# A change to a kernel

A Trainium2 kernel in raw Bass. Each change is traced through the code before it is run; then its result is given, and at the end why.

## The inputs

From the reference program:

~~~python
D_MODEL = 2048
BATCH = 1
SEQ = 256
DEPTH = 1
DEC_BATCH = 8
DEC_SEQ = 8
PAST_LEN = 256
PAGE_SIZE = 128
HEAD_DIM = 128
N_HEADS = D_MODEL // HEAD_DIM
N_ATT_HEADS = N_HEADS // 2
N_GDN_HEADS = N_HEADS - N_ATT_HEADS
W_ATT = N_ATT_HEADS * HEAD_DIM
W_GDN = N_GDN_HEADS * HEAD_DIM
D_IN = 3 * W_ATT + 4 * W_GDN + 2 * N_GDN_HEADS
MOBA_BLOCK = 256
MOBA_TOP_K = 3
Q_CHUNK = 16
GDN_CONV = 4
GDN_CHUNK = 64
D_FF = 256 * ((8 * D_MODEL // 3 + 255) // 256)
FFN_CONV = 3
NUM_BUCKETS = 32
MAX_DISTANCE = 128
EPS = 1e-6
NEG = -1e30
kernel_name = 'hymba_gdn_moba_convffn_step'
_drawn_inputs = setup_inputs
def setup_inputs(seed: int = 0) -> dict:
    key = jax.random.key(seed)
    ks = jax.random.split(key, 24)
    f32 = jnp.float32
    n_pages = PAST_LEN // PAGE_SIZE
    n_pool = (5 * DEC_BATCH * n_pages + 3) // 4
    def nrm(k, shape, s):
        return jax.random.normal(k, shape, f32) * s
    page_table = jax.random.permutation(ks[4], n_pool)[:DEC_BATCH * n_pages].reshape(DEC_BATCH, n_pages).astype(jnp.int32)
    dt = jnp.exp(jax.random.uniform(ks[12], (DEPTH, N_GDN_HEADS), f32, math.log(1e-3), math.log(1e-1)))
    return {
        'x_prompt': nrm(ks[0], (BATCH, SEQ, D_MODEL), 1.0),
        'x_sample': nrm(ks[1], (DEC_BATCH, DEC_SEQ, D_MODEL), 1.0),
        'cache_k': nrm(ks[2], (DEPTH, n_pool, PAGE_SIZE, N_ATT_HEADS, HEAD_DIM), 1.0),
        'cache_v': nrm(ks[3], (DEPTH, n_pool, PAGE_SIZE, N_ATT_HEADS, HEAD_DIM), 1.0),
        'page_table': page_table,
        'state_gdn': nrm(ks[5], (DEPTH, DEC_BATCH, N_GDN_HEADS, HEAD_DIM, HEAD_DIM), 0.1),
        'state_gdn_conv': nrm(ks[6], (DEPTH, DEC_BATCH, GDN_CONV - 1, 3 * W_GDN), 1.0),
        'state_ffn_conv': nrm(ks[7], (DEPTH, DEC_BATCH, FFN_CONV - 1, 2 * D_FF), 1.0),
        'rms_mix_w': 1.0 + nrm(ks[8], (DEPTH, D_MODEL), 0.02),
        'w_in': nrm(ks[9], (DEPTH, D_MODEL, D_IN), D_MODEL ** -0.5),
        'gdn_conv_w': nrm(ks[10], (DEPTH, GDN_CONV, 3 * W_GDN), GDN_CONV ** -0.5),
        'gdn_a_log': jnp.log(jax.random.uniform(ks[11], (DEPTH, N_GDN_HEADS), f32, 1.0, 16.0)),
        'gdn_dt_bias': dt + jnp.log(-jnp.expm1(-dt)),
        'gdn_norm_w': 1.0 + nrm(ks[13], (DEPTH, HEAD_DIM), 0.02),
        'w_out': nrm(ks[14], (DEPTH, D_MODEL, D_MODEL), D_MODEL ** -0.5),
        'rms_ffn_w': 1.0 + nrm(ks[15], (DEPTH, D_MODEL), 0.02),
        'w_up': nrm(ks[16], (DEPTH, D_MODEL, 2 * D_FF), D_MODEL ** -0.5),
        'ffn_conv_w': nrm(ks[17], (DEPTH, FFN_CONV, 2 * D_FF), FFN_CONV ** -0.5),
        'ffn_conv_b': nrm(ks[18], (DEPTH, 2 * D_FF), 0.02),
        'w_down': nrm(ks[19], (DEPTH, D_FF, D_MODEL), D_FF ** -0.5),
        'rel_bias': nrm(ks[20], (NUM_BUCKETS, N_ATT_HEADS), 0.5),
        'final_norm_w': 1.0 + nrm(ks[21], (D_MODEL,), 0.02),
    }
def setup_inputs(seed=0):
    import zlib
    import numpy as np
    out = dict(_drawn_inputs(seed))
    spreads = {}
    factors = {'gdn_norm_w': 6.364, 'rms_ffn_w': 2.745, 'ffn_conv_b': 4.121, 'final_norm_w': 2.765}
    for name, (base, spread) in spreads.items():
        noise = np.random.default_rng([zlib.crc32(name.encode()), seed]).standard_normal(out[name].shape)
        drawn = base * np.exp(spread * noise) if base else spread * noise
        out[name] = jnp.asarray(drawn.astype(out[name].dtype))
    for name, factor in factors.items():
        out[name] = (out[name] * factor).astype(out[name].dtype)
    return out
~~~

## The kernel

This version passes the check below. Parts that the changes do not touch are left out, as marked.

~~~python
import math
import numpy as np
import concourse.bass as bass
from concourse import mybir
F32 = mybir.dt.float32
F32R = mybir.dt.float32r
I32 = mybir.dt.int32
ACT = mybir.ActivationFunctionType
ALU = mybir.AluOpType
AX = mybir.AxisListType
P = 128
DM = 2048
KT = DM // P
SEQ, DB, DT = 256, 8, 8
NS = DB * DT
TOK = SEQ + NS
# ... lines 17 to 28 left out
BLK = 32
LEVELS = [1, 2, 4, 8, 16]
CONST_COLS = {}
def constants():
# ... lines 33 to 54 left out
    for s in LEVELS:
        parts[f"lev{s}"] = (rb // (2 * s) == cb // (2 * s)) & (rb // s != cb // s) & (rb < cb)
# ... lines 57 to 73 left out
UP_ROWS = (0, 2, 3, 1)
# ... lines 75 to 98 left out
    return [("P", "xt", t, q) for t in range(3)]
def setup_steps():
    s = [("V", "init")] + quarter_turns(0) + [("P", "rows")] + quarter_turns(1)
    for q in range(4):
        s += [("A", "xr", 0, q), ("V", "xr", 1, q)] + ([] if q else [("V", "rows")]) + [("A", "xr", 2, q), ("A", "xh", 0, q), ("V", "xl", 0, q), ("A", "xh", 1, q),
              ("V", "xl", 1, q)]
    return s
def row_root_steps(t):
    return [("A", "sq", t), ("V", "ms", t), ("G", "rs", t)]
def late_setup_steps():
    return [("P", "prev"), ("A", "prev"), ("P", "rb"), ("A", "rb"), ("G", "rbout")]
ROOT_AT = 6
LATE = {0: 3, 1: 1}
def end_chunk(n):
    name, p = PAIRS[n]
    return FIRST[name] + 4 * p + 3 + LATE.get(n, 0)
def scalar_steps():
    return [("P", "ab"), ("V", "ab"), ("P", "abt"), ("V", "sc1"), ("A", "sc2"), ("V", "sc3"), ("P", "cum"),
            ("V", "sc4"), ("A", "sc5")]
STATE_HEADS = (1, 2, 3, 0)
STATE_SLOTS = (1, 2, 0, 1)
def decay_steps(k):
    return [("V", "gt", *k), ("P", "cg", *k), ("V", "dm", *k), ("A", "de", *k), ("V", "dc", *k)]
def gdn_steps(g):
    decay = decay_steps((g, 0))
    s = decay[:1] + [("A", "qs", g, 0), ("P", "nr", g, 0), ("V", "ss", g, 0), ("G", "rn", g, 0)] + decay[1:]
    tail = []
    for u in (0, 1, 2):
        k, nxt = (g, u), (g, u + 1)
# ... lines 128 to 142 stand in the diff
            beside[4] += decay[:1]
            beside[8] = decay[1:4]
            beside[16] = decay[4:]
        if u == 0:
# ... lines 147 to 152 stand in the diff
        for l in unit_levels(u):
            s += [("P", "pl", *k, l)] + (tail[1:2] if l == turn_at else []) + [("A", "pl", *k, l)] + (states.pop(0) if states else [])
            if u < 2 and l != unit_levels(u)[-1]:
                s += [("G", "mk", *k, 2 * l)]
            s += (tail[2:] if l == turn_at else []) + [("P", "dx", *k, l), ("V", "dx", *k, l)] + (states.pop(0) if states else [])
            s += beside.get(l, [])
        s += [x for part in states for x in part]
        if u < 2:
            s += [("G", "xd", *k), ("P", "ph", *k), ("A", "ph", *k), ("P", "dh", *k), ("V", "dh", *k),
                  ("P", "pf", *k), ("V", "dg", *k), ("A", "pf", *k), ("P", "df", *k), ("V", "df", *k)]
        if u == 1:
            s += [("P", "ks", *k), ("V", "ks", *k)]
        if u == 2:
            s += [("V", "ks", *k)]
        s += [("P", "u", *k), ("A", "u", *k), ("P", "os", *k)] + ([("A", "uh", g), ("V", "ul", g)] if u == 2 else []) + [("A", "o", *k)]
        if u < 2:
            s += [("V", "st", *k)]
            if u == 1:
                s += [("G", "so", g, 4)]
        s += ([("V", "oc", *k)] if u else []) + [("A", "oq", *k)]
        if u == 2:
            s += [("V", "um", g, 0)]
        s += [("V", "o1", *k), ("G", "or", *k)]
# ... lines 176 to 185 stand in the diff
    s = [("G", "pk", g, 0), ("G", "pk", g, 1)]
    s = s + [("G", "hk", g)] if g else [("G", "hk", g)] + s
    s += [("V", "hk", g), ("P", "hb", g), ("V", "hb", g)]
    for t in range(3):
        s += [("P", "kv", g, t), ("A", "kv", g, t), ("G", "kv", g, t)]
    s += [("G", "pv", g, 2), ("G", "pv", g, 0), ("G", "pv", g, 1), ("G", "pv", g, 3)]
    s += [("P", "S", g, 0), ("V", "S", g, 0), ("A", "E", g, 0)]
    for h in range(4):
        if h < 3:
            s += [("P", "S", g, h + 1), ("V", "S", g, h + 1)]
        s += [("V", "N", g, h), ("P", "T", g, h), ("A", "T", g, h)] + ([("A", "E", g, h + 1)] if h < 3 else [])
        s += [("P", "O", g, h), ("A", "O", g, h)]
    s += [("P", "kt", g, 0), ("G", "qz", g), ("A", "kt", g, 0), ("V", "kt", g, 0), ("V", "qz", g, 0)]
    soft = []
    for q in range(2):
        for b in range(4 * q, 4 * q + 4):
            s += [("P", "SS", g, b)]
            if b < DB - 2:
                s += [("G", "pk", g, b + 2)]
            s += soft[:1]
            if b < DB - 1:
                s += [("P", "kt", g, b + 1)] + soft[1:3] + [("A", "kt", g, b + 1), ("V", "kt", g, b + 1)]
            soft = soft[3:]
            if b == 3:
                s += [("V", "SS", g, 0), ("V", "qz", g, 1), ("A", "SE", g, 0), ("V", "SN", g, 0)]
                soft = [("P", "PT", g, 0), ("A", "PT", g, 0), None,
                        ("P", "PV", g, 0), ("A", "PV", g, 0), None,
                        ("P", "OT", g, 0), ("A", "OT", g, 0), None]
# ... lines 214 to 224 left out
LENGTH = {
    "P": {"nr": 5, "cg": 5, "kk": 12, "tk": 6, "tv": 6, "pl": 6, "dx": 6, "ph": 4, "dh": 6, "pf": 5, "df": 5, "u": 9,
          "os": 20, "ot": 6, "gs": 7,
          "ks": 9, "us": 6, "sh": 11, "kv": 12, "S": 11, "O": 12, "kt": 10, "hb": 6, "SS": 6, "PT": 4, "PV": 16, "OT": 2, "ab": 30},
    "A": {"th": 20, "uh": 20, "sc2": 25, "sc5": 24, "ab": 10, "qs": 10, "pl": 8, "o": 10, "oq": 0, "kv": 16, "E": 14, "SE": 9, "gs": 10, "kt": 8, "PT": 9, "fp": 22},
    "V": {"sc1": 11, "sc3": 50, "sc4": 15, "ss": 0, "gt": 0, "dm": 10, "dc": 0, "kk": 20, "kq": 9, "tk": 0, "bv": 0,
          "o2": 0, "oz": 0, "dx": 10, "dh": 4, "df": 4, "dg": 6, "ks": 8, "st": 0, "oc": 10, "o1": 0, "um": 16, "tl": 12, "ul": 12, "us": 28, "hk": 8,
          "S": 16, "N": 9, "SS": 15, "SN": 7, "kt": 8, "hb": 12, "qz": 3},
    "G": {"rn": 0, "or": 0, "so": 0, "si": 0, "s2": 0, "gs": 0, "zm": 0, "zv": 0, "kv": 0, "pk": 0, "pv": 0, "hk": 110, "mk": 9, "sd": 0, "xd": 0, "qz": 0},
# ... lines 234 to 240 left out
def gdn_first(x, start):
    if x[2:4] in ((0, 0), (1, 0)):
        if x[1] in ("qs", "nr", "gt", "kk"):
# ... lines 244 to 247 left out
def schedule():
# ... lines 249 to 274 left out
    for c in range(NC1):
        for r in range(PARTS):
# ... lines 277 to 293 left out
            for until, last in ((FIRST["a0"] + 3, ("G", "so", 0, 3)), (FIRST["a1"] + 3, ("G", "so", 1, 3)),
# ... lines 295 to 309 left out
TRANSFERS = {"rbcopy", "si", "s2", "so", "gs", "hk", "kv", "pk", "pv"}
# ... lines 311 to 324 left out
def before_group(g):
    return ("V", "us", 0, 3) if g else ("A", "rb")
# ... lines 327 to 336 left out
def build(nc, I, O):
# ... lines 338 to 374 left out
    tk = m.put("tok_k", [P, 4, P])
# ... lines 376 to 386 left out
    S = m.put("state", [P, 4, P])
    xc = m.put("inv_blocks", [P, 4, BLK])
    xtc = m.put("inv_t_blocks", [P, 4, BLK])
    atc = m.put("a_t_blocks", [P, 4, BLK])
    pc = m.put("prod_blocks", [P, 4, BLK])
    lev = m.put("a_t_levels", [P, 4, 4, BLK])
# ... lines 393 to 401 left out
    tks = nc.alloc_sbuf_tensor_at("tok_k_stack", [P, 2, 4, P], F32R, offset=qn_at)
# ... lines 403 to 457 left out
    psB = nc.alloc_psum_tensor("ps_small", [P, 4, 512], F32)
    b0, b1, b2, b3 = (psB[:, i, :] for i in range(4))
    def C(name, n=P, m_=None):
        at, width = CONST_COLS[name]
        return cst[0:n, at:at + (width if m_ is None else m_)]
    cols = {}
    at = 0
    for name, n in (("ssx", 3), ("rsx", 3), ("mh", 8), ("dtb", 8), ("alog", 8), ("ab", 48), ("sa", 24), ("sb", 24),
                    ("beta", 24), ("g", 24), ("cg", 24), ("eg", 24), ("kd", 24), ("eglP", 16), ("eglS", 64),
                    ("eq", 12), ("kx", 12), ("kr", 12), ("cc", 12), ("kc", 12), ("ng", 24), ("hf", 4), ("so", 4), ("ro", 4), ("gm", 64), ("nkd", 24), ("rb", 8), ("tmp", 24), ("ghi", 24), ("glo", 24)):
# ... lines 468 to 475 left out
    def blocks_mask():
        return over_heads(C("blocks"), 4).rearrange("p h (b c) -> p h b c", b=4)
    def over_free(ap, count):
        return ap.unsqueeze(2).broadcast_to([ap.shape[0], ap.shape[1], count])
    def over_heads(ap, count):
        return ap.unsqueeze(1).broadcast_to([ap.shape[0], count, ap.shape[1]])
# ... lines 482 to 495 left out
    done = {"P": sem("pe_step"), "V": sem("dve_step"), "A": sem("act_step"), "G": sem("pool_step")}
    link_sem = {"V": sem("dve_link"), "A": sem("act_link"), "G": sem("pool_link")}
# ... lines 498 to 510 left out
    fin = {k: sem("fin_" + k) for k in ("sq", "sqs", "ss", "ms", "mt", "mr", "r", "w", "t", "ev", "half", "x7", "y0", "y1", "out", "nt", "ne", "no")}
# ... lines 512 to 516 left out
    def after(e, *key):
        e.wait_ge(done[key[0]], TALLY[key])
    def of_sample(name, u, lo, hi):
        return small[NS:2 * NS, cols[name][0] + lo:cols[name][0] + hi] if u == 2 else sm(name, unit(u)[0], lo, hi)
    def out_rows(u):
        return slice(NS, 2 * NS) if u == 2 else slice(0, P)
# ... lines 523 to 526 left out
    def y_rows(t, q):
        return slice(0, P) if t < 2 else slice(0, NS) if q < 2 else slice(NS, P)
# ... lines 529 to 545 left out
    def unit(u):
        return (P, u * P) if u < 2 else (NS, SEQ)
# ... lines 548 to 559 left out
    with block:
        @block.sync
        def _(sp):
# ... lines 563 to 566 left out
            def x_quarter(q):
# ... lines 568 to 571 left out
                sp.dma_start(xraw[0:NS, 2, cols_], sample[:, cols_]).then_inc(x_in[q], 16)
# ... lines 573 to 585 left out
            def up_source(i, q):
                pp_, kind, kq = q // 8, (q // 4) % 2, UP_ROWS[q % 4]
                rows = w_up[kq * CQ * P:(kq + 1) * CQ * P, :].rearrange("(k p) n -> p k n", p=P)
# ... lines 589 to 610 left out
            for ready, count, out, tile_ in (
# ... lines 612 to 615 left out
                    ("y0", 3, samples[:, 0:1024], yo[0:NS, 2, 0:1024]),
                    ("y0", 4, samples[:, 1024:2048], yo[NS:P, 2, 0:1024])):
# ... lines 618 to 621 left out
        def _(act):
            def finish(ins):
                ins.then_inc(done["A"], 1)
# ... lines 625 to 662 left out
            def step(x):
# ... lines 664 to 740 left out
                elif name == "th":
                    g = k[0]
                    after(act, "V", "tk", g, 2)
                    after(act, "P", "cg", g, 2)
                    for i, rows in ((0, low32), (1, next32)):
                        act.activation(tks[rows, i], tk[rows], ACT.Copy)
                    for i, rows in ((0, low32), (1, next32)):
                        ins = act.activation(tks[NS:NS + 32, i], tk[rows], ACT.Copy)
# ... lines 749 to 770 left out
                elif name == "kv":
# ... lines 772 to 774 left out
                    if g == 0 and t == 0:
                        after(act, "V", "us", 1, 3)
# ... lines 777 to 806 left out
                elif name == "PT":
# ... lines 808 to 811 left out
                    finish(act.activation(po[0:NS, :], b3[0:NS, 256:384], ACT.Copy))
# ... lines 813 to 837 left out
                elif name == "fp":
                    r = k[0]
                    after(act, "P", "fp", r)
                    finish(act.activation(pF[:, :, 4 * r:4 * r + 4].rearrange("p f j -> p j f"),
                                          psB[:, r % 2, 0:4 * 88].rearrange("p (j f) -> p j f", j=4), ACT.Copy))
# ... lines 843 to 943 left out
            for d in range(3, 8):
# ... lines 945 to 948 left out
                elif d == 4:
                    new_rows_out(4)
                    act.activation(sm("so", P, 0, 4), C("ones", P, 4), ACT.Sqrt)
# ... lines 952 to 972 left out
        def _(dve):
            def finish(ins):
                ins.then_inc(done["V"], 1)
            def chain(ins):
                link(dve, "V", ins)
            def tt(out, a_, b_, op):
                return dve.tensor_tensor(out, a_, b_, op)
# ... lines 980 to 982 left out
            def evac(n):
                name, p = PAIRS[n]
                bank = 2 * (n % 2)
# ... lines 986 to 992 left out
                two = psA[:, bank:bank + 2, 0:TOK]
                if name[0] == "a":
                    if p == 0:
                        after(dve, "V", "us", g, 3)
                        after(dve, "V", "oz", g, 2)
                        after(dve, "P", "us", g, 3)
                    tt(reg[g][:, kind * 4 + h:kind * 4 + h + 2, :], two, over_heads(root1, 2), ALU.mult).then_inc(evac_done, 1)
                elif kind == 3:
                    tt(zz[:, g * 4 + h:g * 4 + h + 2, :], two, over_heads(root1, 2), ALU.mult).then_inc(z_done, 1)
                else:
# ... lines 1003 to 1006 left out
                    tt(ue[:, :, 3:3 + SEQ], two[:, :, 0:SEQ], over_heads(root1[:, 0:SEQ], 2), ALU.mult)
# ... lines 1008 to 1025 left out
            def add_pair(m_):
# ... lines 1027 to 1029 left out
                bank = 2 * (n % 2)
                k0 = 2 * out_pair(name, p)
                x = xres[:, k0:k0 + 2, :]
                tt(x, psA[:, bank:bank + 2, 0:TOK], x, ALU.add).then_inc(add_done, 1)
# ... lines 1034 to 1042 left out
            def step(x):
# ... lines 1044 to 1056 left out
                elif name == "di":
                    after(dve, "G", "rs", 2)
                    for t in range(3):
                        n, c0 = unit(t)
                        ins = dve.tensor_scalar(diag[0:n, c0:c0 + n], C("ident", n, n), sm("rsx", n, t, t + 1), None, ALU.mult)
                    finish(ins)
                elif name == "root":
                    after(dve, "P", "root")
                    after(dve, "P", "rb")
                    dve.tensor_copy(ones_r[:, :], C("ones"))
# ... lines 1067 to 1088 left out
                elif name == "sc1":
# ... lines 1090 to 1092 left out
                    chain(dve.tensor_copy(sm("ab", NS, 32, 48), b1[0:NS, 32:48]))
                    chain(tt(sm("sa").rearrange("p (u h) -> p u h", u=3),
                             sm("ab").rearrange("p (u c) -> p u c", u=3)[:, :, 0:8], over_heads(sm("dtb"), 3), ALU.add))
                    finish(dve.scalar_tensor_tensor(out=sm("sb"), in0=sm("sa"), scalar=-1.0, in1=sm("sa"),
                                                    op0=ALU.mult, op1=ALU.max))
                elif name == "sc3":
# ... lines 1099 to 1101 left out
                    chain(dve.scalar_tensor_tensor(out=sm("g").rearrange("p (u h) -> p u h", u=3),
                                                   in0=sm("sa").rearrange("p (u h) -> p u h", u=3), scalar=-1.0,
                                                   in1=over_heads(sm("alog"), 3), op0=ALU.mult, op1=ALU.mult))
                    dve.tensor_copy(sm("ghi").bitcast(F32R), sm("g"))
                    chain(dve.tensor_scalar(sm("tmp"), sm("tmp"), 1.0, None, ALU.add))
                    tt(sm("glo"), sm("g"), sm("ghi"), ALU.subtract)
                    dve.reciprocal(sm("beta"), sm("tmp"))
                    finish(tt(sm("gm", NS).rearrange("p (h b) -> p h b", h=8), over_free(sm("g", NS, 16, 24), DB),
                              over_heads(C("batch", NS), 8), ALU.mult))
                elif name == "sc4":
                    after(dve, "P", "cum")
                    dve.tensor_copy(sm("cg", P, 0, 16), b2[:, 0:16])
                    chain(dve.tensor_copy(sm("cg", P, 16, 24), b2[:, 16:24]))
                    tt(sm("nkd", P, 0, 16), b2[:, 24:40], sm("cg", P, 0, 16), ALU.subtract)
                    finish(tt(sm("nkd", NS, 16, 24), b2[0:NS, 40:48], sm("cg", NS, 16, 24), ALU.subtract))
                elif name == "ss":
                    g, u = k
                    n, _ = unit(u)
                    after(dve, "P", "nr", g, u)
                    bank, rows = (b3 if u else b0), out_rows(u)
                    cc, kx = of_unit("cc", n, u), of_unit("kx", n, u)
                    dve.tensor_scalar(small[rows, cols["eq"][0] + 4 * u:cols["eq"][0] + 4 * u + 4], bank[rows, 0:4],
                                      EPS, EPS * P, ALU.add, ALU.mult)
                    chain(dve.tensor_scalar(kx, bank[0:n, 4:8], EPS, None, ALU.add))
                    chain(dve.reciprocal(cc, kx))
                    chain(tt(cc, cc, per_head("beta", n, u, g), ALU.mult))
                    finish(tt(of_unit("kc", n, u), cc, per_head("kd", n, u, g), ALU.mult))
                elif name == "tk":
                    g, u = k
# ... lines 1131 to 1136 stand in the diff
                    after(dve, "P", "tv", g, u)
                    after(dve, "G", "rn", g, u)
                    if u or g:
                        after(dve, "P", "ot", *((g, u - 1) if u else (0, 2)))
                    finish(tt(bv[0:n, :, :], heads(b2[0:n], P), over_free(of_unit("kr", n, u), P), ALU.mult))
                elif name == "gt":
                    g, u = k
                    n, _ = unit(u)
                    if u == 0:
                        after(dve, *before_group(g))
                    upto = over_heads(C("upto" if u < 2 else "upto8", n, n), 4)
                    hi, lo = gates(u)
                    tt(hi[0:n, :, 0:n], upto, over_free(per_head("ghi", n, u, g), n), ALU.mult)
                    finish(tt(lo[0:n, :, 0:n], upto, over_free(per_head("glo", n, u, g), n), ALU.mult))
                elif name == "dm":
                    g, u = k
                    n, _ = unit(u)
                    d_ = decay(u)[0:n, :, 0:n]
                    after(dve, "P", "cg", g, u)
                    chain(tt(d_, heads(b3[0:n], n), over_free(per_head("cg", n, u, g), n), ALU.subtract))
                    finish(dve.scalar_tensor_tensor(out=d_, in0=d_, scalar=0.0,
                                                    in1=over_heads(C("negP" if u < 2 else "neg8", n, n), 4),
                                                    op0=ALU.min, op1=ALU.add))
                elif name == "dc":
                    g, u = k
                    n, _ = unit(u)
                    d_ = decay(u)[0:n, :, 0:n]
                    after(dve, "A", "de", g, u)
                    finish(tt(d_, d_, over_free(of_unit("cc", n, u), n), ALU.mult))
                elif name == "kk":
                    g, u = k
                    n, _ = unit(u)
                    after(dve, "P", "kk", g, u)
                    after(dve, "V", "dc", g, u)
                    for r in range(0, n, BLK):
                        d = slice(r, r + BLK)
                        ins = tt(atc[d], heads(b1[d], n)[:, :, d], decay(u)[d, :, d], ALU.mult)
                    chain(ins)
                    chain(tt(pc[0:n], atc[0:n], over_heads(C("lev1", n), 4), ALU.mult))
                    chain(tt(xtc[0:n], over_heads(C("identB", n), 4), pc[0:n], ALU.subtract))
                    finish(blocks_turn(xc, xtc, n))
                elif name == "kq":
# ... lines 1179 to 1225 left out
                elif name == "st":
# ... lines 1227 to 1236 left out
                elif name == "o1":
# ... lines 1238 to 1240 left out
                    chain(dve.tensor_reduce(of_sample("so", u, 0, 4), pp[rows, :, :], AX.X, ALU.add))
                    finish(dve.scalar_tensor_tensor(out=of_sample("ro", u, 0, 4), in0=of_sample("so", u, 0, 4), scalar=1.0 / P,
# ... lines 1243 to 1256 left out
                elif name == "tl":
                    g = k[0]
                    after(dve, "A", "th", g)
                    tt(tks[next32, 0], tk[low32], tks[low32, 0].bitcast(F32), ALU.subtract)
                    finish(tt(tks[low32, 1], tk[next32], tks[next32, 1].bitcast(F32), ALU.subtract))
                elif name == "ul":
                    g = k[0]
                    after(dve, "A", "uh", g)
                    for i, rows in ((0, low32), (1, next32)):
                        ins = tt(us_[i][NS:NS + 32], ub[rows], us_[i][rows].bitcast(F32), ALU.subtract)
                    finish(ins)
                elif name == "um":
                    g, h = k
                    if h == 0:
                        after(dve, "A", "o", g, 2)
                        after(dve, "V", "ul", g)
                    else:
                        after(dve, "P", "us", g, h - 1)
                    for i in range(2):
                        ins = tt(ums[0:NS + 32, i], over_heads(us_[i][0:NS + 32, STATE_HEADS[h], :].bitcast(F32), 4),
                                 over_free(C("batch4", NS + 32), P), ALU.mult)
                    finish(ins)
                elif name == "us":
                    g, h = k
                    after(dve, "P", "us", g, h)
                    st_ = state(STATE_SLOTS[h])
                    if h < 3:
                        after(dve, "G", "sd", g, h)
                    else:
# ... lines 1286 to 1292 stand in the diff
                    dve.wait_ge(hk_in, 16 * (g + 1))
                    finish(tt(bm[:, :, P:2 * P], bm[:, :, P:2 * P], over_heads(C("causal"), 4), ALU.add))
                elif name == "hb":
                    g = k[0]
                    after(dve, "P", "hb", g)
                    if g == 0:
                        dve.memset(bs[:, 2 * P:2 * P + 32], NEG)
                        dve.memset(bs[:, 2 * P + 64:], NEG)
                    dve.tensor_copy(bs[:, 0:P], b2[:, 0:1].broadcast_to([P, P]))
                    dve.tensor_copy(bs[:, P:2 * P], b2[:, 0:P])
                    win = bs[:, 2 * P + 32:2 * P + 64].rearrange("p (j s) -> p j s", j=4)
                    chain(tt(win, over_heads(b2[:, P:P + DT], 4), over_free(C("own"), DT), ALU.mult))
                    finish(tt(win, win, over_free(C("ownneg"), DT), ALU.add))
                elif name == "S":
                    g, h = k
                    after(dve, "P", "S", g, h)
                    s_ = sc[:, h % 2]
                    b_ = psB[:, h % 2, :]
                    if h == 0:
                        after(dve, "V", "hk", g)
                    dve.scalar_tensor_tensor(out=s_[:, 0:256], in0=b_[:, 0:256], scalar=SCALE, in1=bm[:, h, :],
                                             op0=ALU.mult, op1=ALU.add)
                    chain(dve.scalar_tensor_tensor(out=s_[:, 256:384], in0=b_[:, 256:384], scalar=SCALE,
                                                   in1=bm[:, h, P:2 * P], op0=ALU.mult, op1=ALU.add))
                    dve.tensor_reduce(ast[:, h % 2, 0:1], s_[:, 0:256], AX.X, ALU.max, negate=True)
                    finish(dve.tensor_reduce(ast[:, h % 2, 1:2], s_[:, 256:384], AX.X, ALU.max, negate=True))
                elif name == "N":
                    g, h = k
                    s_ = sc[:, h % 2]
# ... lines 1322 to 1336 left out
                elif name == "SS":
# ... lines 1338 to 1343 left out
                    chain(dve.scalar_tensor_tensor(out=sc[:, q, 256:TOK], in0=b2[:, 256:TOK], scalar=SCALE,
                                                   in1=bs[:, o_:o_ + NS], op0=ALU.mult, op1=ALU.add))
# ... lines 1346 to 1400 left out
            def f_evac(blk, r):
# ... lines 1402 to 1406 left out
                tt(fue[:, kind, :, 2:2 + SEQ], two[:, :, 0:SEQ], over_heads(rs2[:, 0:SEQ], 2), ALU.mult)
# ... lines 1408 to 1451 left out
            def f_add(blk, d):
                dve.wait_ge(mm_done, down_start(blk) + d + 1)
                x = xres[:, 2 * d:2 * d + 2, :]
                bank = 2 * (d % 2)
                tt(x, psB[:, bank:bank + 2, 0:TOK], x, ALU.add).then_inc(f["add"], 1)
# ... lines 1457 to 1512 left out
            for j in range(2):
# ... lines 1514 to 1517 left out
                tt(xres[:, 14 + j, :], psB[:, 2 + j, 0:TOK], xres[:, 14 + j, :], ALU.add).then_inc(fin["x7"], 1)
# ... lines 1519 to 1521 left out
            dve.wait_ge(fin["ss"], 1)
# ... lines 1523 to 1532 left out
            every, low, high = slice(0, P), slice(0, NS), slice(NS, P)
# ... lines 1534 to 1542 left out
        def _(pe):
            def finish(ins):
                ins.then_inc(done["P"], 1)
# ... lines 1546 to 1562 left out
            def project(c):
# ... lines 1564 to 1580 left out
                bank = 2 * (n % 2)
# ... lines 1582 to 1584 left out
                products(c, c % RING, psA[:, bank:bank + 2, :], k0, q == 0, q == per - 1, hi_, lo_, lambda r: quarter(c, r))
# ... lines 1586 to 1589 left out
            def turn(out, in_, n):
                return pe.transpose(out, in_, C("ident", n, n))
            def sum_squares():
                pe.wait_ge(sqs2, 7)
                pe.matmul(b3[:, 0:TOK], C("ones"), rs2[:, :], start=True, stop=False)
                pe.wait_ge(sq2, 8)
                for j in range(2):
                    ins = pe.matmul(b3[:, 0:TOK], C("ones"), sqb[:, 1, j, :], start=False, stop=j == 1)
                ins.then_inc(ssq2, 1)
            def step(x):
# ... lines 1600 to 1611 left out
                elif name == "rb":
                    pe.wait_ge(consts_in, 16)
                    pe.wait_ge(rows_in, 16 * NROWS)
                    finish(pe.matmul(b3[0:NH, 0:3 * P], sm("rb", NBK), C("bucket", NBK), start=True, stop=True))
# ... lines 1616 to 1624 left out
                elif name == "root":
                    after(pe, "V", "di")
                    for t in range(3):
                        n, c0 = unit(t)
                        ins = pe.matmul(b0[:, c0:c0 + n], C("ones", n, P), diag[0:n, c0:c0 + n], start=True, stop=True)
# ... lines 1630 to 1638 left out
                elif name == "abt":
                    after(pe, "V", "ab")
                    after(pe, "A", "prev")
                    for u in range(3):
                        n, c0 = unit(u)
                        ins = pe.matmul(b1[0:n, 16 * u:16 * u + 16], abT[:, c0:c0 + n], C("four16"), start=True, stop=True)
                    finish(ins)
                elif name == "cum":
                    after(pe, "V", "sc3")
                    for u in range(2):
                        gg = sm("g", P, 8 * u, 8 * u + 8)
                        pe.matmul(b2[:, 8 * u:8 * u + 8], C("upto"), gg, start=True, stop=True)
                        pe.matmul(b2[:, 24 + 8 * u:32 + 8 * u], C("ones"), gg, start=True, stop=True)
                    gg = sm("g", NS, 16, 24)
                    for rows in (slice(0, NS), slice(NS, P)):
                        pe.matmul(b2[rows, 16:24], C("upto8", NS, NS), gg, start=True, stop=True)
                    pe.matmul(b2[0:NS, 40:48], C("same8", NS, NS), gg, start=True, stop=True)
                    finish(pe.matmul(b2[:, 64:128], C("ones", NS), sm("gm", NS), start=True, stop=True))
                elif name == "nr":
# ... lines 1658 to 1662 left out
                    else:
                        after(pe, *(("V", "dm", g, 0) if u == 1 else ("V", "st", g, 0)))
                    bank, rows = (b3 if u else b0), out_rows(u)
                    for h in range(4):
                        pe.matmul(bank[rows, h:h + 1], qn[:, h, 0:n], C("ones", P, 1), start=True, stop=True)
                        ins = pe.matmul(bank[0:n, 4 + h:5 + h], kb[:, h, 0:n], C("ones", P, 1), start=True, stop=True)
                    finish(ins)
                elif name in ("tk", "tv"):
                    g, u = k
                    n, c0 = unit(u)
                    if name == "tk":
                        after(pe, "V", "kq", g, u)
                    else:
                        pe.wait_ge(silu_done, 6 * g + 6)
                        after(pe, "V", "tk", g, u)
                    for h in range(4):
                        ins = turn(b2[0:n, h * P:(h + 1) * P], reg[g][:, (4 if name == "tk" else 8) + h, c0:c0 + n], P)
                    finish(ins)
                elif name == "cg":
                    g, u = k
                    n = unit(u)[0]
                    after(pe, "V", "gt", *k)
                    if u:
                        after(pe, "V", "ss", g, u)
                        if u == 2:
                            after(pe, "V", "oz", g, 0)
                    elif g:
                        after(pe, "V", "oz", 0, 2)
                    ones = ones_r[0:n, :]
                    hi, lo = gates(u)
                    pe.matmul(heads(b3, n), ones, hi[0:n, :, 0:n], start=True, stop=False)
                    finish(pe.matmul(heads(b3, n), ones, lo[0:n, :, 0:n], start=False, stop=True))
                elif name == "kk":
                    g, u = k
                    n, c0 = unit(u)
                    pe.wait_ge(silu_done, 6 * g + 4)
                    after(pe, *(("A", "o", g, u - 1) if u else before_group(g)))
                    for h in range(4):
                        kT_ = reg[g][:, 4 + h, c0:c0 + n]
                        pe.matmul(b1[0:n, h * n:(h + 1) * n], kT_, kT_, start=True, stop=True)
                        ins = pe.matmul(b2[0:n, h * n:(h + 1) * n], kT_, reg[g][:, h, c0:c0 + n], start=True, stop=True)
                    finish(ins)
# ... lines 1705 to 1711 stand in the diff
                            after(pe, *(("V", "oc", g, 1) if u == 2 else ("A", "pf", g, 0)))
                    else:
                        after(pe, "V", "dx", g, u, l // 2)
                    for h in range(4):
                        for r in range(0, n, BLK):
                            d = slice(r, r + BLK)
                            ins = pe.matmul(heads(b0[d], BLK)[:, h], lev[d, LEVELS.index(l) - 1, h, :], xc[d, h, :], start=True, stop=True)
                    finish(ins)
                elif name == "dx":
                    n = unit(k[1])[0]
                    after(pe, "A", "pl", *k)
                    if k[2] == 2:
                        after(pe, "V", "kq", *k[0:2])
                    for h in range(4):
                        for r in range(0, n, BLK):
                            d = slice(r, r + BLK)
                            ins = pe.matmul(heads(b1[d], BLK)[:, h], xtc[d, h, :], pc[d, h, :], start=True, stop=True)
                    finish(ins)
                elif name == "ph":
                    after(pe, "V", "dx", *k, LEVELS[-1])
                    after(pe, "V", "kq", *k)
                    for h in range(4):
                        for r in (0, 64):
                            ins = pe.matmul(heads(b0[r + 32:r + 64], BLK)[:, h], at_[r:r + 32, h, r + 32:r + 64],
                                            xc[r:r + 32, h, :], start=True, stop=True)
                    finish(ins)
                elif name == "dh":
                    after(pe, "A", "ph", *k)
# ... lines 1740 to 1757 left out
                elif name == "ks":
                    g, u = k
                    n, c0 = unit(u)
                    after(pe, "V", "st", g, 0)
# ... lines 1762 to 1770 left out
                        after(pe, "V", "dx", g, u, LEVELS[2])
                    for h in range(4):
                        if u < 2:
                            ins = pe.matmul(b1[:, h * P:(h + 1) * P], xt[:, h, :], bv[:, h, :], start=True, stop=True)
                            continue
                        for r in range(0, n, BLK):
                            d = slice(r, r + BLK)
                            ins = pe.matmul(b1[d, h * P:(h + 1) * P], xtc[d, h, :], bv[d, h, :], start=True, stop=True)
                    finish(ins)
                elif name == "os":
                    g, u = k
                    n, c0 = unit(u)
                    after(pe, "A", "u", g, u)
                    if u < 2:
                        after(pe, "V", "dg", g, u)
                        after(pe, "V", "dm", g, u + 1)
                    if u == 1:
                        after(pe, "V", "ks", g, u)
                    else:
                        after(pe, "V", "bv", g, u)
                    for h in range(4):
                        o = slice(h * P, (h + 1) * P)
                        ins = pe.matmul(b2[out_rows(u), o], qk[0:n, h, 0:n], ub[0:n, h, :], start=True, stop=True)
                        if u == 1:
                            pe.matmul(b0[:, o], reg[g][:, h, c0:c0 + n], S[:, h, :], start=True, stop=True)
                        if u < 2:
                            ins = pe.matmul(b3[:, o], tk[0:n, h, :], ub[0:n, h, :], start=True, stop=True)
                    finish(ins)
                elif name == "ot":
# ... lines 1800 to 1806 stand in the diff
                elif name == "sh":
                    g, h = k
                    slot = (0, 1, 2, 0)[h]
                    pe.wait_ge(s_in[slot], 16 * (2 * g + 1, 2 * g + 1, g + 1, 2 * g + 2)[h])
                    if h == 0:
                        after(pe, "G", "zm", g)
                        after(pe, "V", "oz", g, 1)
                    for r in range(4):
                        for part, kind in ((0, 8), (NS, 0)):
                            for j in range(2):
                                b = 4 * j + r
                                ins = pe.matmul(b3[part + 32 * j:part + 32 * j + 32, h * P:(h + 1) * P],
                                                reg[g][:, kind + h, 32 * b:32 * b + 32], state(slot)[:, b, :],
                                                start=h == 0 and r == 0, stop=h == 3 and r == 3, skip_group_check=True)
                    finish(ins)
                elif name == "us":
                    g, h = k
# ... lines 1824 to 1830 stand in the diff
                    pe.wait_ge(new_done, 12)
                    after(pe, "V", "us", 1, 2)
                    rows = gnew[:, :, :].rearrange("p r f -> p (r f)")
                    for r in range(6):
                        n = min(P, 648 - r * P)
                        ins = turn((b0 if r < 4 else b1)[0:n, r % 4 * P:r % 4 * P + P], rows[:, r * P:r * P + n], P)
                    finish(ins)
                elif name == "kv":
                    g, t = k
                    n, c0 = unit(t)
                    pe.wait_ge(evac_done, 16 + 6 * g + 4)
                    after(pe, *(("A", "kv", g, 0) if t == 2 else ("V", "hb", g)))
                    for kind, bank in ((1, b0 if t == 1 else b2), (2, b1 if t == 1 else b3)):
                        for h in range(4):
                            ins = turn(bank[0:n, h * P:(h + 1) * P], reg[g][:, 4 * kind + h, c0:c0 + n], P)
                    finish(ins)
                elif name == "S":
                    g, h = k
                    if h == 0:
                        pe.wait_ge(evac_done, 16 + 6 * g + 6)
                        after(pe, "A", "kv", g, 1)
                    if h >= 2:
                        after(pe, "V", "S", g, h - 2)
                    qT, kT_ = reg[g][:, h, :], reg[g][:, 4 + h, :]
                    pe.matmul(psB[:, h % 2, 0:SEQ], qT[:, P:SEQ], kT_[:, 0:SEQ], start=True, stop=True)
                    finish(pe.matmul(psB[:, h % 2, SEQ:SEQ + P], qT[:, 0:P], kT_[:, 0:P], start=True, stop=True))
                elif name == "T":
                    g, h = k
                    after(pe, "V", "N", g, h)
                    if h == 0:
                        after(pe, "A", "kv", g, 2)
                    s_ = sc[:, h % 2]
                    turn(b2[:, 0:P], s_[:, 256:384], P)
                    turn(b2[:, P:2 * P], s_[:, 0:P], P)
# ... lines 1865 to 1872 left out
                elif name == "hb":
# ... lines 1874 to 1878 left out
                    for h in range(4):
                        ins = pe.matmul(b2[32 * h:32 * h + 32, 0:P + DT], C("rep8"), bm[:, h, 0:P + DT], start=True, stop=True)
                    finish(ins)
                elif name == "kt":
# ... lines 1883 to 1889 left out
                    for i, bank in ((0, b0), (1, b1)):
                        for h in range(4):
                            ins = turn(bank[:, h * P:(h + 1) * P], kp[:, b % 2, i, h, :], P)
# ... lines 1893 to 1909 left out
                elif name == "PT":
# ... lines 1911 to 1915 left out
                    finish(turn(b3[0:NS, 2 * P:3 * P], sc[:, q, 2 * P:TOK], P))
                elif name == "PV":
# ... lines 1918 to 1926 left out
                    for h in range(4):
                        ins = pe.matmul(b3[32 * h:32 * h + 32, 384:512], po[0:NS, 32 * h:32 * h + 32], vt[0:NS, 2, h, :],
# ... lines 1929 to 1933 left out
                elif name == "fp":
# ... lines 1935 to 1938 left out
                    for j in range(4):
                        ins = turn(psB[:, r % 2, 88 * j:88 * j + 88], frow[0:88, 4 * r + j, :], 88)
# ... lines 1941 to 1948 left out
            def up(c, blk, q):
# ... lines 1950 to 1957 left out
                bank = 2 * (pair % 2)
                products(c, q % RING, psA[:, bank:bank + 2, :], UP_ROWS[turn_] * CQ, turn_ == 0, turn_ == 3, xhi, xlo)
            def down(c, blk, d, par, first_tile=None):
# ... lines 1961 to 1964 left out
                bank = 2 * (d % 2)
                products(c, d % RING, psB[:, bank:bank + 2, :], 0, True, True, hhi[:, par], hlo[:, par], first_tile=first_tile)
# ... lines 1967 to 1989 left out
            def last_sums():
# ... lines 1991 to 1993 left out
                def add(x, first, last):
                    for t, rows in ((0, slice(0, P)), (1, slice(0, P)), (2, slice(0, NS)), (2, slice(NS, P))):
# ... lines 1996 to 2003 left out
                add(sqb[:, 1, 1, :], False, True).then_inc(fin["ss"], 1)
            def turn_y(q):
                pe.wait_ge(fin["w"], 2 * q + 2)
                pe.wait_ge(*((fin["ev"], 3 * q) if q else (fin["ne"], 5)))
                for t in range(3):
                    n, c0 = unit(t)
                    for j in range(4):
                        out, tile_ = psA[y_rows(t, q), t, j * P:(j + 1) * P], xn[:, q % 2, j, c0:c0 + n]
                        if y_rows(t, q).start:
                            ins = pe.matmul(out, tile_, C("ident"), start=True, stop=True)
# ... lines 2014 to 2031 left out
        def _(pool):
            def finish(ins):
                ins.then_inc(done["G"], 1)
# ... lines 2035 to 2062 left out
            def step(x):
# ... lines 2064 to 2073 left out
                elif name == "rn":
                    u = k[1]
                    n = unit(u)[0]
                    after(pool, "V", "ss", *k)
                    finish(pool.tensor_tensor(of_unit("kr", n, u), of_unit("kx", n, u), sm("hf", n), ALU.pow))
                elif name == "mk":
                    g, u, l = k
                    n = unit(u)[0]
                    after(pool, "V", "kk", g, u)
                    finish(pool.tensor_tensor(lev[0:n, LEVELS.index(l) - 1], atc[0:n], over_heads(C(f"lev{l}", n), 4), ALU.mult))
# ... lines 2084 to 2104 left out
                elif name in ("si", "s2"):
                    g, h = k if name == "si" else (k[0], 0)
                    slot = (0, 1, 2, 0)[h] if name == "si" else 1
                    if name == "s2":
# ... lines 2109 to 2111 left out
                    elif h == 2:
                        after(pool, "A", "o", g, 1)
                        after(pool, "V", "st", g, 1)
# ... lines 2115 to 2122 left out
                elif name == "sd":
                    g, h = k
                    after(pool, "P", "sh", g, STATE_HEADS[h])
                    a0 = (4 * g + STATE_HEADS[h]) * DB
                    st_ = state(STATE_SLOTS[h])
                    finish(pool.tensor_tensor(st_, st_, over_free(sm("eglS", P, a0, a0 + DB), P), ALU.mult))
                elif name == "so":
                    g, h = k
                    if h == 4:
                        after(pool, "V", "st", g, 1)
                        pool.dma_start(O["sp"][0, 0, 4 * g:4 * g + 4].rearrange("h d e -> d h e"), S[:, :, :]).then_inc(st_out, 16)
                    else:
                        after(pool, "V", "us", g, h)
                        slot = STATE_SLOTS[h]
                        pool.dma_start(O["ss"][0, :, 4 * g + STATE_HEADS[h]].rearrange("b d e -> d b e"), state(slot))\
# ... lines 2138 to 2151 left out
                elif name == "hk":
                    g = k[0]
                    if g == 0:
                        pool.wait_ge(rb_copied, 16)
                        pool.wait_ge(s_out[2], 32)
                        after(pool, "P", "us", 1, 3)
# ... lines 2158 to 2172 left out
                elif name in ("pk", "pv"):
# ... lines 2174 to 2192 left out
                    elif (g, name, b) == (0, "pv", 0):
                        after(pool, "V", "us", 1, 3)
# ... lines 2195 to 2220 left out
                    link(pool, "G", pool.tensor_tensor(two[:, 0, :], two[:, 0, :], two[:, 1, :], ALU.add))
# ... lines 2222 to 2251 left out
            def f_pads(blk, r, par):
# ... lines 2253 to 2258 left out
                for j in range(2):
                    old = pF[:, blk * 4 + kind * FT + r // 2 * 2 + j, 4:20].rearrange("p (b r) -> p b r", b=DB)
                    ins = pool.tensor_tensor(fue[:, kind, j, 2 + SEQ:338].rearrange("p (b s) -> p b s", b=DB)[:, :, 0:2],
                                             old, C("ones", P, 16).rearrange("p (b r) -> p b r", b=DB), ALU.mult)
# ... lines 2263 to 2292 left out
_OUTS = [("yp", (1, SEQ, DM)), ("ys", (DB, DT, DM)), ("kp", (1, 1, SEQ, NH, P)), ("vp", (1, 1, SEQ, NH, P)),
         ("sp", (1, 1, NH, P, P)), ("gcp", (1, 1, 3, 3 * W)), ("fcp", (1, 1, 2, 2 * DFF)),
         ("ks", (1, DB, DT, NH, P)), ("vs", (1, DB, DT, NH, P)), ("ss", (1, DB, NH, P, P)),
# ... lines 2296 to 2302 left out
    I = {n[3:-5]: nc.dram_tensor(n, a.shape, mybir.dt.from_np(a.dtype), kind="ExternalInput").ap() for n, a in arrays.items()}
# ... lines 2304 to 2307 left out
~~~

## The check

Each version is built for the chip and then run in the instruction-level simulator with its race detector on. The run must end, and the outputs must be finite and agree with the reference within bounds. A version can fail by a data race, a semaphore race, a deadlock, NaN or inf, wrong values, a read of memory that it has not written, or a refusal by the build. The simulator fills memory that was never written with NaN and refuses most reads of bytes that still belong to an earlier tile.

## Change 1, to the kernel above

~~~diff
--- before.py
+++ after.py
@@ -128,15 +128,15 @@
         s += [("P", "kk", *k)]
         if u < 2:
             s += [("A", "qs", *nxt)]
-        s += [("V", "kk", *k), ("G", "mk", *k, 2)]
+        s += [("V", "kk", *k)] + ([("G", "mk", *k, 2)] if u < 2 else [])
         if u == 1:
             s += [("G", "si", g, 0), ("G", "si", g, 1)]
         if u == 2:
             s += [("G", "mk", *k, 4), ("G", "zm", g), ("G", "si", g, 2)]
-        s += [("V", "kq", *k)]
+        s += [("V", "kq", *k)] + ([("V", "mk", *k, 2)] if u == 2 else [])
         if u < 2:
             s += [("P", "nr", *nxt), ("V", "ss", *nxt), ("G", "rn", *nxt)]
-        s += tail[:1] + [("P", "tk", *k), ("V", "tk", *k)] + ([("A", "th", g), ("V", "tl", g)] if u == 2 else [])
+        s += tail[:1] + [("P", "tk", *k), ("V", "tk", *k)]
         beside = {2: [("P", "tv", *k), ("V", "bv", *k)], 4: []}
         if u < 2:
             decay = decay_steps(nxt)
@@ -147,6 +147,8 @@
             beside[4] = beside.pop(2) + beside[4]
         if u == 1:
             beside[2] += [("G", "zv", g)]
+        if u == 2:
+            beside[2] += [("A", "th", g), ("V", "tl", g)]
         states = [[], [("P", "sh", g, 0), ("G", "si", g, 3)], [("P", "sh", g, 1), ("G", "sd", g, 0)],
                   [("P", "sh", g, 2), ("G", "sd", g, 1)], [("P", "sh", g, 3), ("G", "sd", g, 2)]] if u == 2 else []
         turn_at = 4 if u == 1 else 2
@@ -176,10 +178,10 @@
         tail = [("V", "o2", *k), ("P", "ot", *k), ("V", "oz", *k)]
     for j in range(4):
         s += [("P", "us", g, j)] + ([("V", "um", g, j + 1)] if j < 3 else [])
-        s += [("V", "us", g, j), ("G", "so", g, j)] + ([("G", "s2", g)] if j == 1 else [])
+        s += (tail[:1] if j == 1 else []) + [("V", "us", g, j), ("G", "so", g, j)] + ([("G", "s2", g)] if j == 1 else [])
     if g:
         s += [("P", "gs"), ("A", "gs"), ("G", "gs")]
-    return s + tail
+    return s + tail[1:]
 def unit_levels(u):
     return LEVELS[1:] if u < 2 else LEVELS[1:3]
 def att_steps(g):
@@ -1131,6 +1133,8 @@
                     n, _ = unit(u)
                     after(dve, "P", "tk", g, u)
                     finish(tt(tk[0:n, :, :], heads(b2[0:n], P), over_free(of_unit("kc", n, u), P), ALU.mult))
+                elif name == "mk":
+                    finish(tt(lev[0:NS, 0], atc[0:NS], over_heads(C("lev2", NS), 4), ALU.mult))
                 elif name == "bv":
                     g, u = k
                     n, _ = unit(u)
@@ -1286,7 +1290,7 @@
                         dve.wait_ge(s_in[STATE_SLOTS[h]], 16 * (2 * g + 2))
                         a0 = (4 * g + STATE_HEADS[h]) * DB
                         chain(tt(st_, st_, over_free(sm("eglS", P, a0, a0 + DB), P), ALU.mult))
-                    bank = h % 2 * 2
+                    bank = 2 - h % 2 * 2
                     finish(tt(st_, psB[:, bank:bank + 2, :].rearrange("p k (b e) -> p (k b) e", b=4), st_, ALU.add))
                 elif name == "hk":
                     g = k[0]
@@ -1705,7 +1709,7 @@
                 elif name == "pl":
                     g, u, l = k
                     n = unit(u)[0]
-                    after(pe, "G", "mk", *k)
+                    after(pe, *(("V", "mk", *k) if (u, l) == (2, 2) else ("G", "mk", *k)))
                     if l == 2:
                         after(pe, "V", "kk", g, u)
                         if u:
@@ -1800,7 +1804,7 @@
                     n = unit(k[1])[0]
                     rows = out_rows(k[1])
                     after(pe, "V", "o2", *k)
-                    after(pe, *(("V", "ss", k[0], 2) if k[1] == 0 else ("V", "st", k[0], 1) if k[1] == 1 else ("V", "us", k[0], 3)))
+                    after(pe, *(("V", "ss", k[0], 2) if k[1] == 0 else ("V", "st", k[0], 1) if k[1] == 1 else ("V", "us", k[0], 2)))
                     for h in range(4):
                         ins = pe.transpose(b3[:, h * n:(h + 1) * n], bv[rows, h, :], cst[rows, rows])
                     finish(ins)
@@ -1824,7 +1828,7 @@
                     after(pe, "V", "um", g, h)
                     after(pe, *(("V", "us", g, h - 2) if h > 1 else ("V", "oc", g, 2) if h else ("A", "o", g, 2)))
                     for i in range(2):
-                        ins = pe.matmul(psB[:, h % 2 * 2 + i, :], tks[0:NS + 32, i, STATE_HEADS[h], :],
+                        ins = pe.matmul(psB[:, 2 - h % 2 * 2 + i, :], tks[0:NS + 32, i, STATE_HEADS[h], :],
                                         ums[0:NS + 32, i].rearrange("p b e -> p (b e)"), start=True, stop=True)
                     finish(ins)
                 elif name == "gs":
~~~

### Trace

1. The hunks, in the diff's order.
 - Hunk 1: for u=2 the level-2 mask step `mk` moves from G to V, after `kq`, touching `lev[0:64, 0]` and `atc`; `th`/`tl` leave their place after `tk` (buffers `tks`, `tk`).
 - Hunk 2: `th`/`tl` join `beside[2]` for u=2.
 - Hunk 3: the last unit's `o2` goes in front of V `us` 1, and the tail keeps `ot`, `oz`.
 - Hunk 4: a DVE `mk` body.
 - Hunks 5 and 8: the `us` bank base becomes `2 - h % 2 * 2`, on V and on PE.
 - Hunk 6: `pl` at (u, l) = (2, 2) waits V `mk`.
 - Hunk 7: `ot` for u=2 waits V `us` 2 instead of `us` 3.

2. V `mk`. The new line is `tt(lev[0:NS, 0], atc[0:NS], over_heads(C("lev2", NS), 4), ALU.mult)`. The index agrees with the old body: `LEVELS.index(2) - 1` = 0. The operands are SBUF views of 64 partitions from 0, legal for DVE. Are the `atc` bytes visible? In `kk` they are written first, and then `chain(ins)` links before `pc` is formed, so the write of `atc` has completed before the later DVE work. Is the slot still being read by u=1's `pl` at level 2? V `kk` for u=2 waits on P `kk` for u=2, which follows u=1's `pl` in the PE list, and the skill page on TensorE states that matmuls complete in program order. This closes.

3. `pl` and the key. The step is `("V", "mk", *k, 2)`, that is (g, 2, 2). The wait builds `("V", "mk", *k)` with k = (g, 2, 2), the same tally key. At level 4 it still waits on `("G", "mk", g, 2, 4)`, which remains in the list. `LENGTH["V"]` has no "mk", but it also has no "ab", which is a scheduled V step, so a missing length does not by itself refuse.

4. `th`/`tl` moved. Could PE read `tks` before `tl` has written it? `us` 0 waits `after(pe, "V", "um", g, h)` with h=0. `um` 0 is emitted much later than the `dx` at level 2, so V's counter at `um` 0 lies past `tl`. The rows that `th` writes are covered, since `tl` waits on `("A", "th", g)`. `th` itself waits on V `tk` and P `cg` of u=2; both stand earlier in the list. No cycle appears.

5. `o2` moved. The V order at the end of a group becomes um1, us0, um2, o2, us1, um3, us2, us3. P `ot` waits on V `o2`. The body of `o2` is left out; its producer G `or` is listed earlier. Nothing printed makes it depend on a later `us`.

6. New banks, run by hand. The base is 2 for h=0, 0 for h=1, 2 for h=2, 0 for h=3. So h=0 and 2 fill b2 and b3, and h=1 and 3 fill b0 and b1. V uses the same expression, so producer and consumer agree.

7. First trip, h=0, into b2/b3. b2 rows 64:128 hold the `os` product and b3 the `sh` product. PE waits on A `o` (g, 2) and V `um` (g, 0). Does V `oc` still read these banks? The list puts `oc` before `um` 0 on V, and V's count passes `oc` before it reaches `um` 0; the DVE queue is strict FIFO. Closed by the `um` wait. For h=1 the target is b0/b1; b1 held `u`'s output, which A `u` copied before `os` began (`after(pe, "A", "u", g, u)`). Closed.

8. Middle and last trips. h=2 into b2/b3 waits V `us` 0, the reader of those banks. h=3 into b0/b1 waits V `us` 1, likewise. The distance of two still fits.

9. `ot` for u=2 writes b3. The last `us` in b3 is now h=2, and its reader is V `us` 2, which the new wait names. h=3 no longer touches b3. Closed.

10. Who else follows `us` in the small banks? For group 1 the list continues `[("P", "gs"), ("A", "gs"), ("G", "gs")]`. The `gs` body on PE is not changed: `pe.wait_ge(new_done, 12)`, `after(pe, "V", "us", 1, 2)`, then `turn((b0 if r < 4 else b1)[0:n, ...], ...)` for r = 0..5. It writes b0 with r = 0..3 and b1 with r = 4, 5. Does the wait on `us` 2 still free those banks? Before the change h=2 used b0/b1 and h=3 used b2/b3, so `us` 2 was exactly the last reader. Now h=3 is in b0/b1, and its reader is V `us` (1, 3): `tt(st_, psB[:, bank:bank + 2, :]..., st_, ALU.add)` with bank = 0.

11. Does anything else order `gs` behind V `us` (1, 3)? PE order puts `gs` after P `us` 3, which orders the two writes only. V `us` 3 can start its add only once P `us` 3 is done; for h=3 it first waits on `s_in` and runs a `chain` multiply on the state. At that time PE has P `us` 3 finished and V `us` 2 finished, and may start `gs`. Another PE step placed between could carry a wait, but the next one, `ot`, comes after `gs` in this list and itself waits on `us` 2, not on `us` 3. The increments of `new_done` are left out; the step uses it for `gnew`, the rows being transposed, and no printed line ties it to V `us` 3. So the PE transposes into b0/b1 and the DVE read of b0/b1 are unordered. All 128 partitions of V's read meet the transposes' rows in the same quadrants. The skill page on PSUM says that a TensorE write and a VectorE read in one bank and quadrant collide and that nothing arbitrates them.

12. Remaining places. Group 1's first `kk` waits on V `us` (0, 3), which still covers the `us` readers of all four banks. Attention's `kv` on ACT and `hk` on POOL wait on (1, 3) steps. `nr` for group 1 writes b0; its u=0 wait is left out.

13. Weighing: the `mk`, `th`, `o2` and `ot` edits hold by the printed waits. The bank swap leaves `gs` waiting for a reader of the other pair. No printed wait orders that pair, and the overlap is likely on timing as well, since V `us` 3 has a multiply before its read. The forecast is a data race on PSUM banks 0 and 1 between `gs` and V `us` (1, 3); lost state values in the `ss` output would be a later symptom.

Verdict before the run: it fails with a data race (chance of passing: 6 in 100).

### Result

The version failed with a data race.

~~~text
PsumBankConflict: PSUM bank conflict (core 0): DVE READ(ps_small) and the earlier PE WRITE(ps_small) both use PSUM bank 4, partitions 0-31, and nothing orders them: the earlier instruction is PE instruction #3202 and engine DVE is only synchronized with PE instructions through #3174.
Prior Instruction I-10017 :  PE Matmult out=[dt.float32@ps_small_set+384:[[2048, 128], [1, 128]]] in=[dt.float32@consts_55_set:[[1796, 128], [1, 128]], dt.float32@gdn_new_85_set+384:[[648, 128], [1, 128]]] start_tensor_calc=True stop_tensor_calc=True is_transpose=True tile_size=(128, 128) tile_position=(0, 0) 
Current Instruction I-4322 : DVE TensorTensor wait:S[dve_link]>=83 out=[dt.float32@state_s_81_set+1024:[[2048, 128], [1, 1024]]] in=[dt.float32@ps_small_set:[[2048, 128], [1, 1024]], dt.float32@state_s_81_set+1024:[[2048, 128], [1, 1024]]] op=AluOpType.add  update:S[dve_step]++1
~~~

## Trying a fix

Steps 10 and 11 found it: PE #3202 is the `gs` transpose r = 3 into `b0` (ps_small+384), and I-4322 is V `us` (1, 3) adding from base 0 into slot 1, state_s+1024. PE `gs` must wait for that reader; hunk 5 moved it there.

~~~diff
--- before.py
+++ after.py
@@ -1834,5 +1834,5 @@
                 elif name == "gs":
                     pe.wait_ge(new_done, 12)
-                    after(pe, "V", "us", 1, 2)
+                    after(pe, "V", "us", 1, 3)
                     rows = gnew[:, :, :].rearrange("p r f -> p (r f)")
                     for r in range(6):
~~~

V counts its `us` 3 step only when the add that reads `b0` and `b1` is done, so the transposes then follow it; `us` 2 is covered too. V `us` 3 needs P `us` 3, which precedes `gs` on PE, and the reload from `s2`, which precedes Pool's `gs`, so no cycle appears. The remaining risk is a left-out wait, such as that of `nr` at u = 0 of group 1, which also writes `b0`. That weighs little. Chance of passing: 88 in 100.

The patched version passed the check.

The run confirms that the wait on V `us` (1, 3) orders the transposes behind the last add and that no deadlock arises; the patched version was not run on a chip. It cures the fault and keeps every hunk, but `gs` can no longer overlap that add and its multiply. In group 1 `ot` comes after `gs` on PE, so there it too is again held behind V `us` 3, and the earlier wait that hunk 7 gave it has effect in group 0 only. The left-out `nr` wait was only weighed as a risk. The other hunks passed together; none was tested alone.

## Why change 1 failed

The rule comes from the Trainium skill's page "PSUM — Partial Sum Buffer": TensorE and VectorE accesses to one bank and quadrant need an order between them. In the passing kernel h=2 used b0/b1, so the old wait of `gs` named exactly their last reader. On a chip (not run) the page says the hardware raises `PSUM_COLLISION` rather than arbitrating, and a transpose that lands first would overwrite the products: harm.

The trace in hindsight. Step 10 decided it, by asking which `us` read b0/b1 before and after the swap; step 11 followed it to the unordered pair, and both hold. Step 11's doubt over the left-out `new_done` increments is settled: the message says nothing orders the pair. Step 5 rested on the left-out body of `o2`, and step 12 left open the `nr` wait; the patched version changes neither and passed in the simulator. The lost `ss` values of step 13 were not observed, since the failing run stopped at the bank conflict. Its "PSUM banks 0 and 1" are `b0` and `b1`, counted within `ps_small`; the message gives the PSUM bank of `b0` as 4.

To carry over. When a change swaps which PSUM banks alternating steps use, list every later access to those banks from another engine and check that it is ordered after the step that now uses them last, by its own wait or through another step, including accesses whose own code is unchanged.
